# A change to a kernel

A Trainium2 kernel in raw Bass. Each change is traced through the code before it is run; then its result is given, and at the end why.

## The inputs

From the reference program:

~~~python
D_MODEL = 1024
BATCH = 1
SEQ = 1024
DEPTH = 2
DEC_BATCH = 8
DEC_SEQ = 8
PAST_LEN = 2048
PAGE_SIZE = 128
HEAD_DIM = 64
N_HEADS_A = 8
N_KV_A = 2
N_HEADS_B = 8
N_KV_B = 8
N_ATTN_HEADS = N_HEADS_A + N_HEADS_B
WINDOW_A = 128
DILATED_BRANCHES = ((128, 1), (512, 4), (2048, 16))
WINDOW_B = 2048
BLK = 128
POOL_WINDOWS = (2, 4, 8, 16)
N_POOL_GROUPS = 4
POOL_GROUP = D_MODEL // N_POOL_GROUPS
POOL_CTX = 15
D_FF = 4 * D_MODEL
N_ATTN_LAYERS = (DEPTH + 1) // 2
N_POOL_LAYERS = DEPTH // 2
RMS_EPS = 1e-6
NEG = -1e30
Q_A = N_HEADS_A * HEAD_DIM
Q_B = N_HEADS_B * HEAD_DIM
KV_A_W = N_KV_A * HEAD_DIM
KV_B_W = N_KV_B * HEAD_DIM
D_IN = Q_A + Q_B + 2 * KV_A_W + 2 * KV_B_W
D_MIX = Q_A + Q_B
kernel_name = "hybrid_swa_sink_dilated_pool_decoder_step"
_drawn_inputs = setup_inputs
def setup_inputs(seed: int = 0) -> dict:
    key = jax.random.key(seed)
    ks = jax.random.split(key, 16)
    nrm = jax.random.normal
    f32 = jnp.float32
    buf_a = min(WINDOW_A, PAST_LEN)
    buf_b = min(WINDOW_B, PAST_LEN)
    return {
        'x_prompt': nrm(ks[0], (BATCH, SEQ, D_MODEL), f32),
        'x_sample': nrm(ks[1], (DEC_BATCH, DEC_SEQ, D_MODEL), f32),
        'cache_a_k': nrm(ks[2], (N_ATTN_LAYERS, DEC_BATCH, buf_a, N_KV_A, HEAD_DIM), f32),
        'cache_a_v': nrm(ks[3], (N_ATTN_LAYERS, DEC_BATCH, buf_a, N_KV_A, HEAD_DIM), f32),
        'cache_b_k': nrm(ks[4], (N_ATTN_LAYERS, DEC_BATCH, buf_b, N_KV_B, HEAD_DIM), f32),
        'cache_b_v': nrm(ks[5], (N_ATTN_LAYERS, DEC_BATCH, buf_b, N_KV_B, HEAD_DIM), f32),
        'state_pool': nrm(ks[6], (N_POOL_LAYERS, DEC_BATCH, POOL_CTX, D_MODEL), f32),
        'norm_g': 1.0 + 0.05 * nrm(ks[7], (DEPTH, 4, D_MODEL), f32),
        'attn_w_in': nrm(ks[8], (N_ATTN_LAYERS, D_MODEL, D_IN), f32) * D_MODEL ** -0.5,
        'attn_w_out': nrm(ks[9], (N_ATTN_LAYERS, D_MIX, D_MODEL), f32) * D_MIX ** -0.5,
        'attn_sinks': 0.5 * nrm(ks[10], (N_ATTN_LAYERS, N_HEADS_A), f32),
        'pool_w': nrm(ks[11], (N_POOL_LAYERS, N_POOL_GROUPS, POOL_GROUP, POOL_GROUP), f32) * POOL_GROUP ** -0.5,
        'pool_scale': 1.0 + 0.1 * nrm(ks[12], (N_POOL_LAYERS, D_MODEL), f32),
        'mlp_w1': nrm(ks[13], (DEPTH, D_MODEL, D_FF), f32) * D_MODEL ** -0.5,
        'mlp_w2': nrm(ks[14], (DEPTH, D_FF, D_MODEL), f32) * D_FF ** -0.5,
    }
def setup_inputs(seed=0):
    import zlib
    import numpy as np
    out = dict(_drawn_inputs(seed))
    spreads = {}
    factors = {}
    for name, (base, spread) in spreads.items():
        noise = np.random.default_rng([zlib.crc32(name.encode()), seed]).standard_normal(out[name].shape)
        drawn = base * np.exp(spread * noise) if base else spread * noise
        out[name] = __import__('jax').numpy.asarray(drawn.astype(out[name].dtype))
    for name, factor in factors.items():
        out[name] = (out[name] * factor).astype(out[name].dtype)
    return out
~~~

## The kernel

This version passes the check below. Parts that the changes do not touch are left out, as marked.

~~~python
from contextlib import ExitStack
import numpy as np
import concourse.bass as bass
from concourse import mybir
F32 = mybir.dt.float32
F32R = mybir.dt.float32r
ALU = mybir.AluOpType
ACT = mybir.ActivationFunctionType
AX = mybir.AxisListType
P = 128
D = 1024
KT = D // P
# ... lines 13 to 15 left out
NS = NB * NQ
TOK = SEQ + NS
PT = SEQ // P
NT = PT + 1
TOKEN_CHUNKS = ((0, 384), (384, 384), (768, 320))
HD = 64
NH = 8
# ... lines 23 to 35 left out
CT = FAR_TILES + NEAR_TILES
def tile_start(t):
    return t * P if t < PT else TOK - P
def new_columns(t):
    return (slice(t * P, (t + 1) * P), slice(0, P)) if t < PT else (slice(SEQ, TOK), slice(P - NS, P))
def slope(n):
    return 2.0 ** (-8.0 * (n + 1) / 16)
def branch_bias(dist, n):
    count = sum(((dist >= 0) & (dist <= w) & (dist % d == 0)).astype(np.float64) for w, d in BRANCHES)
# ... lines 45 to 47 left out
def shape_constants():
    q = np.arange(P)[:, None]
    prompt_a = np.stack([window_bias(P + q - np.arange(2 * P), h) for h in range(NH)], 1)
    prompt_b = np.stack([branch_bias(SEQ - P + q - np.arange(SEQ), NH + h) for h in range(NH)], 1)
    prompt = np.concatenate([np.maximum(x * 8, NEG).reshape(P, -1) for x in (prompt_a, prompt_b)], 1)
    rows = np.empty((CT, P), np.int64)
    p = np.arange(P)
    for t in range(FAR_TILES):
        rows[t] = 16 * (16 * t + p // 8) + p % 8
    for t in range(NEAR_TILES):
        rows[FAR_TILES + t] = FAR + t * P + p
    sample_b = np.zeros((P, CT * P + NQ))
    sample_a = np.zeros((NH * NQ, P + NQ))
    new = np.arange(NQ)
    for h in range(NH):
        for i in range(NQ):
            sample_b[32 * (h // 2) + NQ * (h % 2) + i] = np.concatenate(
                [branch_bias(PAST + i - rows.ravel(), NH + h), branch_bias(i - new, NH + h)])
            sample_a[NQ * h + i] = np.concatenate([window_bias(P + i - p, h), window_bias(i - new, h)])
    pool = np.zeros((P, 4, 3, P), np.float32)
    pool_own = np.zeros((P, 4, NS), np.float32)
    pool_ctx = np.zeros((NB * CTX, 4, NS), np.float32)
# ... lines 70 to 97 left out
class Core:
    def __init__(self, nc, ctx):
        self.nc, self.ctx = nc, ctx
        self.stage_sems = []
        self.ps = ctx.enter_context(nc.psum_tensor("ps", [P, 8, 512], F32))
# ... lines 103 to 106 left out
    def sb(self, name, shape, dt=F32, ctx=None, side=None):
        return (ctx or self.ctx).enter_context(self.nc.sbuf_tensor(name, shape, dt, side=side))
    def sem(self, name):
        self.stage_sems.append(self.nc.alloc_semaphore(name=name))
        return self.stage_sems[-1]
# ... lines 112 to 119 left out
    def banks(self, first, n, width=512):
        return self.ps[:, first:first + n, :].rearrange("p a b -> p (a b)")[:, 0:n * 512 if width == 512 else width]
    def feature_banks(self, first):
        return self.banks(first, 2).rearrange("p (k c) -> p k c", k=KT)
def token_rows(prompt, sample, t):
    if t < PT:
        return [(slice(0, P), prompt[t * P:(t + 1) * P, :])]
    return [(slice(0, P - NS), prompt[SEQ - (P - NS):SEQ, :]), (slice(P - NS, P), sample[0:NS, :])]
# ... lines 128 to 140 left out
def root(core, pool, ms, rstd, shifted, ready, t):
    nc = core.nc
    col = slice(t, t + 1)
# ... lines 144 to 146 left out
class PostNorm:
# ... lines 148 to 160 left out
    def load(self, sp, src, t, pre=None):
# ... lines 162 to 166 left out
        for rows, piece in token_rows(*src, t):
            sp.dma_start(self.x(t)[rows, :], piece).then_inc(self.x_in[t % n], 16)
    def store(self, sp, dst, t):
        sp.wait_ge(self.added, t + 1)
        for rows, piece in stored_rows(*dst, t):
            sp.dma_start(piece, self.x(t)[rows, :]).then_inc(self.stored[t % len(self.slots)], 16)
# ... lines 173 to 216 left out
class Turned:
    def __init__(self, core, tag, xn, ps, xT_hi, xT_lo):
        self.xn, self.ps, self.xT_hi, self.xT_lo = xn, ps, xT_hi, xT_lo
        self.turned = core.sem(tag + "turned")
        self.hi_done = core.sem(tag + "hi_done")
        self.lo_done = core.sem(tag + "lo_done")
# ... lines 223 to 225 left out
    def turn(self, core, pe, pre, t):
        pe.wait_ge(pre.normed, t + 1)
        n = len(self.ps)
        if t >= n:
            pe.wait_ge(self.lo_done, t - n + 1)
        for k in range(KT):
# ... lines 232 to 234 left out
    def take_hi(self, nc, act, t):
        act.wait_ge(self.turned, t + 1)
        c, new = new_columns(t)
        nc.scalar.activation(self.xT_hi[:, :, c], self.ps[t % len(self.ps)][:, :, new], ACT.Copy).then_inc(self.hi_done, 1)
    def take_lo(self, nc, dve, t):
        dve.wait_ge(self.hi_done, t + 1)
        c, new = new_columns(t)
        nc.vector.tensor_tensor(self.xT_lo[:, :, c], self.ps[t % len(self.ps)][:, :, new],
                                self.xT_hi[:, :, c].bitcast(F32), ALU.subtract).then_inc(self.lo_done, 1)
def in_project(core, x_src, gain, w_in, xT_hi, xT_lo, qT, kaT, kbT, v, outs):
# ... lines 245 to 249 left out
    with ExitStack() as mem:
        raw = core.sb("in_raw", [P, 2, KT, W], F32, mem)
        w_hi = core.sb("in_w_hi", [P, 2, KT, W], F32R, mem)
        w_lo = core.sb("in_w_lo", [P, 2, KT, W], F32R, mem)
# ... lines 254 to 256 left out
        x = qT[:, 0:xs, 0:D]
        xn = qT[:, xs:xs + 2, 0:D]
        x_in = [core.sem(f"in_x_in{s}") for s in range(xs)]
        pre = PreNorm(core, "in_pre_", qT[:, xs + 2, 0:D], qT[:, xs + 3, 0:D])
        tn = Turned(core, "in_x_", xn, [core.feature_banks(2 + 2 * i) for i in range(2)], xT_hi, xT_lo)
        raw_in = [core.sem(f"in_raw_in{s}") for s in range(2)]
        hi_done = core.sem("in_hi_done")
        lo_done = core.sem("in_lo_done")
# ... lines 265 to 272 left out
        def k_store(n, t):
            rows = slice(0, P) if t < PT else slice(P - NS, P)
            if n == 0:
                if t < PT - 1:
                    return None
                return (outs["prompt_a_k"] if t < PT else outs["sample_a_k"])[:, :], rows, slice(0, P)
            c = (n - 1) * W
            dst = outs["prompt_b_k"][t * P:(t + 1) * P, c:c + W] if t < PT else outs["sample_b_k"][:, c:c + W]
            return dst, rows, slice(0, W)
        stored_before = {}
        count = [0] * ks
        for i in range(NK * NT):
            stored_before[i] = count[i % ks]
            count[i % ks] += k_store(i // NT, i % NT) is not None
        arrived = [16 * sum(4 if chunks[j] < 2 else 1 for j in range(n % 2, n + 1, 2)) for n in range(len(chunks))]
        with nc.Block() as block:
            @block.sync
            def _(sp):
                def load_x(t):
                    if t >= xs:
                        sp.wait_ge(pre.normed, t - xs + 1)
                    for rows, src in token_rows(*x_src, t):
                        sp.dma_start(x[rows, t % xs, :], src).then_inc(x_in[t % xs], 16)
                load_x(0)
                sp.dma_start(pre.gain, gain.partition_broadcast(P)).then_inc(pre.gain_in, 16)
                for n, c in enumerate(chunks):
# ... lines 299 to 304 left out
                    if n >= 2:
                        sp.wait_ge(lo_done, n - 1)
# ... lines 307 to 309 left out
                    for j in range(2):
                        for half in range(2):
                            src = half * W + (2 * c + j) * HD
                            dst = (2 * j + half) * HD
                            sp.dma_start(raw[:, n % 2, :, dst:dst + HD],
                                         w_rows[:, :, src:src + HD]).then_inc(raw_in[n % 2], 16)
            @block.gpsimd
            def _(pool):
                pre.root(core, pool, 0)
                pre.root(core, pool, 1)
                for i in range(NK * NT):
# ... lines 321 to 323 left out
                    if (piece := k_store(n, t)) is not None:
                        dst, rows, cols = piece
                        pool.wait_ge(kv_taken, i + 1)
                        pool.dma_start(dst, k_rows[rows, i % ks, cols]).then_inc(k_stored[i % ks], 16)
# ... lines 328 to 337 left out
            def _(act):
                def split(n):
# ... lines 340 to 344 left out
                    nc.scalar.activation(w_hi[:, n % 2], raw[:, n % 2], ACT.Copy).then_inc(hi_done, 1)
# ... lines 346 to 352 left out
                for n in range(NKV):
                    for t in range(NT):
# ... lines 355 to 363 left out
                        if n < NK:
# ... lines 365 to 368 left out
                            op = nc.scalar.activation(k_rows[:, i % ks, :], got, ACT.Copy)
                            if n == 0:
                                op = nc.scalar.activation(v[:, t, 0:P], got[:, P:W], ACT.Copy)
                        else:
                            c = P + (n - NK) * W
                            op = nc.scalar.activation(v[:, t, c:c + W], got, ACT.Copy)
# ... lines 375 to 377 left out
                for m in range(KT):
                    act.wait_ge(q_ready, m + 1)
                    for j, (c, w) in enumerate(TOKEN_CHUNKS):
                        op = nc.scalar.activation(qT[:, m, c:c + w], core.ps[:, 3 * (m % 2) + j, 0:w], ACT.Copy)
# ... lines 382 to 386 left out
            def _(dve):
                def lo(n):
                    dve.wait_ge(hi_done, n + 1)
                    nc.vector.tensor_tensor(w_lo[:, n % 2], raw[:, n % 2], w_hi[:, n % 2].bitcast(F32),
                                            ALU.subtract).then_inc(lo_done, 1)
# ... lines 392 to 396 left out
                lo(0)
# ... lines 398 to 409 left out
                for i in range(NT):
# ... lines 411 to 414 left out
                    if i == 4:
                        lo(1)
# ... lines 417 to 419 left out
                for n in range(NK):
# ... lines 421 to 423 left out
                    lo(n + 2)
                for n in range(NK + 2, len(chunks)):
                    lo(n)
            @block.tensor
            def _(pe):
# ... lines 429 to 439 left out
                for n in range(NKV):
                    pe.wait_ge(lo_done, n + 1)
                    for t in range(NT):
                        i = n * NT + t
                        if n == 0:
                            pe.wait_ge(tn.lo_done, t + 1)
# ... lines 446 to 450 left out
                        for k in range(KT):
                            for a, b in ((xT_hi, w_hi), (xT_hi, w_lo), (xT_lo, w_hi)):
                                last = nc.tensor.matmul(core.ps[:, 6 + i % 2, 0:W], a[:, k, c:c + P], b[:, n % 2, k, :],
                                                        start=(k == 0 and b is w_hi and a is xT_hi),
                                                        stop=(k == KT - 1 and a is xT_lo))
                        last.then_inc(kv_ready, 1)
                        if 1 <= i <= NK * NT:
                            turn(i - 1)
                for m in range(KT):
                    n = NKV + m // 2
                    pe.wait_ge(lo_done, n + 1)
                    if m == 0:
                        pe.wait_ge(kT_taken, NK * NT)
                    if m >= 2:
                        pe.wait_ge(q_taken, m - 1)
                    for k in range(KT):
                        for a, b in ((w_hi, xT_hi), (w_hi, xT_lo), (w_lo, xT_hi)):
                            lhs = a[:, n % 2, k, (m % 2) * P:(m % 2 + 1) * P]
                            for j, (c, w) in enumerate(TOKEN_CHUNKS):
                                last = nc.tensor.matmul(core.ps[:, 3 * (m % 2) + j, 0:w], lhs, b[:, k, c:c + w],
                                                        start=(k == 0 and a is w_hi and b is xT_hi),
                                                        stop=(k == KT - 1 and a is w_lo))
                    last.then_inc(q_ready, 1)
def prompt_attention(core, qT, kaT, kbT, v, prompt_bias, sinks):
    nc = core.nc
    SB = 7
    LAG = 5
    WA, WB = 2 * P, SEQ
    HEADS = 2 * NH
    with ExitStack() as mem:
        bias = core.sb("pa_bias", [P, NH * (WA + WB)], F32, mem)
        bias_a = bias[:, 0:NH * WA].rearrange("p (h c) -> p h c", h=NH)
        bias_b = bias[:, NH * WA:].rearrange("p (h c) -> p h c", h=NH)
# ... lines 484 to 491 stand in the diff
        den = core.sb("pa_den", [P, PT, HEADS], F32, mem)
# ... lines 493 to 499 stand in the diff
        biased = core.sem("pa_biased")
        exped = core.sem("pa_exped")
        rden_ready = core.sem("pa_rden_ready")
        normed = core.sem("pa_normed")
        turned = core.sem("pa_turned")
        copied = [core.sem("pa_copied_act"), core.sem("pa_copied_dve")]
# ... lines 506 to 513 stand in the diff
            return j + 4 * half if j < 4 else 2 * (j - 4) + half
        def first_tile(u):
            i, j, _ = parts_of(u)
            return 0 if j >= 4 else max(0, i - 1)
        def n_tiles(u):
            return u // HEADS + 1 - first_tile(u)
        groups = [(u, g, min(2, n_tiles(u) - g)) for u in range(0, U, 2) for g in range(0, n_tiles(u), 2)]
        of_pair = {}
        for n, (u, _, _) in enumerate(groups):
            of_pair.setdefault(u, []).append(n)
        def groups_at(step):
            u = step - LAG
            mine = of_pair.get(u - u % 2, [])
            cut = (len(mine) + 1) // 2
            return mine[cut:] if u % 2 else mine[:cut]
        STEPS = U + LAG
        def turned_after(u):
            return of_pair[u - u % 2][-1] + 1
        def score_chunks(u):
            w = n_tiles(u) * P
            left = w if w <= 512 else 384 if w <= 768 else 512
            chunks = [(512 - left, 0, left)]
# ... lines 536 to 544 stand in the diff
        def split_pieces(step):
            i, at = step // HEADS, step % HEADS
            if step < 0:
                return [0, 1, 2]
            if at == NH + 1 and i + 1 < PT:
                return [3 * (i + 1), 3 * (i + 1) + 1]
            return [3 * i + 2] if at == 1 and 0 < i < PT else []
        def piece_views(n):
            i, kind = divmod(n, 3)
# ... lines 554 to 566 stand in the diff
                eng.wait_ge(scored, HEADS * (i - 1) + NH * kind)
        with nc.Block() as block:
            @block.sync
            def _(sp):
                sp.dma_start(bias[:, 0:NH * WA], prompt_bias[:, 0:NH * WA]).then_inc(tables_in[0], 16)
                sp.dma_start(sink_b[:], sinks.partition_broadcast(P)).then_inc(tables_in[0], 16)
                table_b = prompt_bias[:, NH * WA:].rearrange("p (h c) -> p h c", h=NH)
                for x, c in ((1, slice(WB - 2 * P, WB)), (2, slice(0, WB - 2 * P))):
# ... lines 575 to 588 stand in the diff
                def high_parts(step):
                    for n in split_pieces(step):
                        wait_for_scores(act, n)
                        for x, hi, lo in piece_views(n):
                            nc.scalar.activation(hi, x, ACT.Copy).then_inc(hi_done, 1)
                def copy(n):
                    _, _, k = groups[n]
                    act.wait_ge(turned, n + 1)
                    if n >= 2:
# ... lines 598 to 606 stand in the diff
                        if copier[n] == 0:
                            copy(n)
                    if step < U:
                        u = step
                        i, j, half = parts_of(u)
                        w = n_tiles(u) * P
                        act.wait_ge(biased, u + 1)
                        d = 2 * j + half
                        row = probs[:, u % SB, 0:w + (j < 4)]
                        nc.scalar.activation(row, row, ACT.Exp, bias=least[:, i, d:d + 1], scale=-1.0,
                                             accum_out=den[:, i, d:d + 1]).then_inc(exped, 1)
                    high_parts(step)
            @block.vector
            def _(dve):
                def take_outputs(u):
# ... lines 622 to 634 stand in the diff
                for step in range(STEPS + 1):
                    if step < U:
                        u = step
                        i, j, half = parts_of(u)
                        h = head(j, half)
                        d = 2 * j + half
                        w = n_tiles(u) * P
                        dve.wait_ge(scored, u + 1)
                        if u >= SB:
                            dve.wait_ge(turned, turned_after(u - SB))
                        if j < 4:
                            table, start = bias_a[:, h, WA - w:], neg_sink[:, h:h + 1]
                            nc.vector.tensor_copy(probs[:, u % SB, w:w + 1], start)
                        else:
                            if i in (0, 2) and d == NH:
                                dve.wait_ge(tables_in[1 + i // 2], 16)
                            table, start = bias_b[:, h, WB - w:], -NEG
                        nc.vector.tensor_tensor_reduce(probs[:, u % SB, 0:w], score_ps(u), table, -0.125, start,
                                                       ALU.add, ALU.min, least[:, i, d:d + 1]).then_inc(biased, 1)
                    if 1 <= step <= U:
                        i, d = divmod(step - 1, HEADS)
                        dve.wait_ge(exped, step)
                        nc.vector.reciprocal(rden[:, i, d:d + 1], den[:, i, d:d + 1]).then_inc(rden_ready, 1)
                    for n in groups_at(step):
                        if copier[n] == 1:
                            dve.wait_ge(turned, n + 1)
                            if n >= 2:
                                dve.wait_ge(multiplied, n - 1)
                            k = groups[n][2]
                            nc.vector.tensor_copy(pT[:, n % 2, 0:2 * k * P],
                                                  core.ps[:, 4 + n % 2, 0:2 * k * P]).then_inc(copied[1], 1)
                    if 1 <= step <= U:
                        dve.wait_ge(rden_ready, step)
                        row = probs[:, (step - 1) % SB, 0:n_tiles(step - 1) * P]
                        nc.vector.tensor_scalar(row, row, rden[:, i, d:d + 1], None, ALU.mult).then_inc(normed, 1)
                    u = step - LAG - 2
                    if u >= 0 and u % NH == NH - 1:
                        take_outputs(u)
                take_outputs(U - 1)
# ... lines 674 to 693 stand in the diff
                        pe.wait_ge(normed, u + 2)
                    if n >= 2:
                        wait_for_copy(n - 2)
                    for half in range(2):
                        for t in range(k):
                            c = (half * k + t) * P
                            last = nc.tensor.transpose(core.ps[:, 4 + n % 2, c:c + P],
                                                       probs[:, (u + half) % SB, (g + t) * P:(g + t + 1) * P],
                                                       core.identity[:])
                    last.then_inc(turned, 1)
                def multiply(n):
                    u, g, k = groups[n]
                    i, j, _ = parts_of(u)
                    if g == 0 and j % 4 == 0 and i > 0:
                        pe.wait_ge(o_taken, 2 * i - 1 + j // 4)
                    wait_for_copy(n)
                    for t in range(k):
                        kt = first_tile(u) + g + t
                        for half in range(2):
                            vc = half * HD if j < 4 else P + (2 * (j - 4) + half) * HD
                            c = (half * k + t) * P
                            last = nc.tensor.matmul(core.ps[half * HD:(half + 1) * HD, 6 + j // 4,
                                                            j % 4 * P:(j % 4 + 1) * P],
                                                    v[:, kt, vc:vc + HD], pT[:, n % 2, c:c + P],
# ... lines 718 to 724 stand in the diff
                        if n >= 1:
                            multiply(n - 1)
                multiply(len(groups) - 1)
def sample_attention(core, qT, kaT, kbT, v, cache, sinks, bias_b, bias_a):
    nc = core.nc
    HQ = NH * NQ
    PAIRS = NH // 2
    W = CT * P
    OWN = W + P
    RING = 3
    with ExitStack() as mem:
        kb = core.sb("sa_kb", [P, CT, 512], F32, mem)
        vb = core.sb("sa_vb", [P, 2, CT, 512], F32, mem)
        ka = core.sb("sa_ka", [P, 2, P], F32, mem)
        va = core.sb("sa_va", [P, 2, P], F32, mem)
        kT = core.sb("sa_kT", [P, CT, PAIRS, P], F32, mem)
        kT_a = core.sb("sa_kT_a", [P, P], F32, mem)
        q_b = core.sb("sa_q_b", [P, NB, PAIRS, 32], F32, mem)
        q_a = core.sb("sa_q_a", [P, NB, HQ], F32, mem)
        table_b = core.sb("sa_table_b", [P, W + NQ], F32, mem)
        table_a = core.sb("sa_table_a", [HQ, P + NQ], F32, mem)
        sink = core.sb("sa_sink", [HQ, 1], F32, mem)
        pb = core.sb("sa_pb", [P, 2, OWN], F32, mem)
        pa = core.sb("sa_pa", [HQ, 2, 2 * P], F32, mem)
        pT = core.sb("sa_pT", [P, CT + 1, P], F32, mem)
        pT_a = core.sb("sa_pT_a", [P, 2, HQ], F32, mem)
        m_cache = core.sb("sa_m_cache", [P, NB, 2], F32, mem)
        m = core.sb("sa_m", [P, NB, 2], F32, mem)
        neg_m = core.sb("sa_neg_m", [P, NB, 2], F32, mem)
        den = core.sb("sa_den", [P, NB, 5], F32, mem)
        den_sum = core.sb("sa_den_sum", [P, NB, 2], F32, mem)
        rden = core.sb("sa_rden", [P, NB, 2], F32, mem)
        o = core.sb("sa_o", [P, 2 * P], F32, mem)
# ... lines 758 to 766 left out
        scored = core.sem("sa_scored")
        cache_biased = core.sem("sa_cache_biased")
        biased = core.sem("sa_biased")
# ... lines 770 to 792 left out
        def copy_entry(copy, n):
            kind, b, x = order[n]
            if kind == "key" and x < CT:
                return copy(kT[:, x], core.ps[:, bank(n), :].rearrange("p (c k) -> p c k", c=PAIRS))
            if kind == "key":
                return copy(kT_a[:], core.ps[:, bank(n), 0:P])
            first, count = PG[x]
            if first is None:
# ... lines 801 to 803 left out
        def wait_for_entry(eng, n):
            kind, b, x = order[n]
            if kind == "key":
                eng.wait_ge(keys_turned, KG * b + x + 1)
                if b >= 1:
                    eng.wait_ge(scored, b)
# ... lines 810 to 813 left out
        score_b = core.banks(4, 3)
        score_a = core.ps[0:HQ, 7, 0:P + NQ]
        with nc.Block() as block:
            @block.sync
            def _(sp):
# ... lines 819 to 841 left out
                for h in range(NH):
# ... lines 843 to 856 left out
            def _(act):
                def copies(kind, b, count):
                    for x in range(count):
                        n = at[kind, b, x]
                        if n % 2 == 0:
                            wait_for_entry(act, n)
                            copy_entry(lambda out, in_: nc.scalar.activation(out, in_, ACT.Copy), n).then_inc(copied[0], 1)
                def exps(b):
                    act.wait_ge(negated, b + 1)
                    own = slice(W + P - NS + b * NQ, W + P - NS + (b + 1) * NQ)
                    own_a = slice(own.start - W + P, own.stop - W + P)
# ... lines 868 to 882 left out
            def _(dve):
                def copies(kind, b, count):
                    for x in range(count):
                        n = at[kind, b, x]
# ... lines 887 to 889 left out
                def softmax(b):
                    x = b % 2
                    own = slice(W + P - NS + b * NQ, W + P - NS + (b + 1) * NQ)
                    own_a = slice(own.start - W + P, own.stop - W + P)
                    dve.wait_ge(scored, b + 1)
# ... lines 895 to 902 left out
                    nc.vector.tensor_tensor_reduce(pb[:, x, own], score_b[:, W:W + NQ], table_b[:, W:W + NQ], 0.125,
                                                   m_cache[:, b, 0:1], ALU.add, ALU.max, m[:, b, 0:1]).then_inc(biased, 1)
                    nc.vector.tensor_tensor_reduce(pa[:, x, own_a], score_a[:, P:P + NQ], table_a[:, P:P + NQ], 0.125,
                                                   m_cache[0:HQ, b, 1:2], ALU.add, ALU.max,
                                                   m[0:HQ, b, 1:2]).then_inc(biased, 1)
                    dve.wait_ge(biased, 2 * (b + 1))
# ... lines 909 to 928 left out
                def o_take(b):
                    dve.wait_ge(o_turned, b + 1)
                    for half in range(2):
                        rows = slice(half * HD, (half + 1) * HD)
                        out = qT[rows, :, SEQ + b * NQ:SEQ + (b + 1) * NQ]
                        got_b = core.ps[rows, 3, 2 * P:3 * P].rearrange("p (c x) -> p c x", c=PAIRS)
                        got_a = core.ps[rows, 3, 3 * P:3 * P + HQ].rearrange("p (s j i) -> p s j i", s=2, j=PAIRS)
                        nc.vector.tensor_copy(out[:, PAIRS:, :], got_b[:, :, half * NQ:(half + 1) * NQ])
                        last = nc.vector.tensor_copy(out[:, 0:PAIRS, :], got_a[:, half])
# ... lines 938 to 941 left out
                for half in range(2):
                    rows = slice(half * HD, (half + 1) * HD)
                    for j in range(PAIRS):
                        c = half * HQ // 2 + j * NQ
                        nc.vector.tensor_copy(q_a[rows, :, c:c + NQ],
                                              qT[rows, j, SEQ:TOK].rearrange("p (b i) -> p b i", b=NB))
                        nc.vector.tensor_copy(q_b[rows, :, j, half * NQ:(half + 1) * NQ],
                                              qT[rows, PAIRS + j, SEQ:TOK].rearrange("p (b i) -> p b i", b=NB)
                                              ).then_inc(q_ready, 1)
                for b in range(NB + 2):
# ... lines 952 to 957 left out
                    if b < NB:
                        if b == 0:
                            dve.wait_ge(tables_in, 16 * (2 + NH))
# ... lines 961 to 966 left out
            def _(pe):
# ... lines 968 to 983 left out
                def score(b):
                    for n in (at["key", b, KG - 1], at["key", b, KG - 2]):
                        pe.wait_ge(*copied_by(n))
                    if b >= 1:
                        pe.wait_ge(biased, 2 * b)
                    own = slice(SEQ + b * NQ, SEQ + (b + 1) * NQ)
# ... lines 990 to 999 left out
                    nc.tensor.matmul(score_a[:, P:P + NQ], q_a[:, b, :], kaT[:, own], start=True,
                                     stop=True).then_inc(scored, 1)
                def turn_probs(b):
                    pe.wait_ge(normed, b + 1)
                    for g, (first, count) in enumerate(PG):
                        n = at["prob", b, g]
                        bank_free(n)
                        for x in range(count):
                            if first is None:
# ... lines 1009 to 1045 left out
def out_project(core, oT, w_out, x_src, x_dst, post_gain, pre_gain, xT_hi, xT_lo):
    nc = core.nc
    with ExitStack() as mem:
        o_hi = core.sb("out_o_hi", [P, 2, KT, P], F32R, mem)
        o_lo = core.sb("out_o_lo", [P, 2, KT, P], F32R, mem)
        w_hi = core.sb("out_w_hi", [P, KT, D], F32R, mem)
        w_lo = core.sb("out_w_lo", [P, KT, D], F32R, mem)
        rows = core.sb("out_rows", [P, 2, D], F32, mem)
        xn = core.sb("out_xn", [P, 2, D], F32, mem)
        gains = core.sb("out_gains", [P, 2, D], F32, mem)
        pn = PostNorm(core, "out_", [rows[:, s, :] for s in range(2)], gains[:, 0, :], core.banks(2, 2))
        pre = PreNorm(core, "out_pre_", gains[:, 1, :], core.banks(2, 2))
# ... lines 1058 to 1064 left out
        def w_pieces(k):
            if k >= KT // 2:
                return [(slice(0, P), w_out[k * P:(k + 1) * P, :])]
            return [(slice(h * HD, (h + 1) * HD), w_out[(k + 4 * h) * HD:(k + 4 * h + 1) * HD, :]) for h in range(2)]
        arrived = [16 * sum(len(w_pieces(j)) for j in range(k % 2, k + 1, 2)) for k in range(KT)]
        def y_of(t):
            return core.banks(4 + 2 * (t % 2), 2)
        def o_tile(t):
            return oT[:, :, tile_start(t):tile_start(t) + P]
        with nc.Block() as block:
            @block.sync
            def _(sp):
                for k in range(KT):
                    if k >= 2:
                        sp.wait_ge(w_lo_done, k - 1)
                    for part, src in w_pieces(k):
                        sp.dma_start(rows[part, k % 2, :], src).then_inc(raw_in[k % 2], 16)
                sp.dma_start(pn.gain, post_gain.partition_broadcast(P)).then_inc(pn.gain_in, 16)
                sp.dma_start(pre.gain, pre_gain.partition_broadcast(P)).then_inc(pre.gain_in, 16)
                sp.wait_ge(w_lo_done, KT)
# ... lines 1085 to 1092 left out
            def _(act):
                def split_o(t):
                    if t >= 2:
                        act.wait_ge(y_ready, t - 1)
                    nc.scalar.activation(o_hi[:, t % 2], o_tile(t), ACT.Copy).then_inc(o_hi_done, 1)
                for k in range(KT):
# ... lines 1099 to 1101 left out
                    nc.scalar.activation(w_hi[:, k, :], rows[:, k % 2, :], ACT.Copy).then_inc(w_hi_done, 1)
# ... lines 1103 to 1121 left out
            def _(dve):
# ... lines 1123 to 1128 left out
                for k in range(KT):
# ... lines 1130 to 1132 left out
                    nc.vector.tensor_tensor(w_lo[:, k, :], rows[:, k % 2, :], w_hi[:, k, :].bitcast(F32),
# ... lines 1134 to 1147 left out
            def _(pe):
                def multiply(t, k):
                    for a, b in ((o_hi, w_hi), (o_hi, w_lo), (o_lo, w_hi)):
                        for n in range(2):
                            last = nc.tensor.matmul(core.ps[:, 4 + 2 * (t % 2) + n, :], a[:, t % 2, k, :],
                                                    b[:, k, n * 512:(n + 1) * 512],
                                                    start=(k == 0 and a is o_hi and b is w_hi),
                                                    stop=(k == KT - 1 and a is o_lo))
                    if k == KT - 1:
                        last.then_inc(y_ready, 1)
                pe.wait_ge(o_lo_done, 2)
                for k in range(KT):
# ... lines 1160 to 1162 left out
                for t in range(2, NT):
                    pe.wait_ge(o_lo_done, t + 1)
                    pe.wait_ge(pn.scaled, t - 1)
                    for k in range(KT):
# ... lines 1167 to 1170 left out
def mlp(core, tag, xT_hi, xT_lo, w1, w2, y, x_src, x_dst, post_gain, pre_gain=None):
    nc = core.nc
    w1_rows = w1.rearrange("(k p) n -> p k n", p=P)
    with ExitStack() as mem:
# ... lines 1175 to 1180 left out
        rows = core.sb(tag + "rows", [P, 4, D], F32, mem, side="right")
        offset = nc.sbuf_top
        w1_hi = nc.alloc_sbuf_tensor_at(tag + "w1_hi", [P, 2, KT, P], F32R, offset=offset)
        w1_lo = nc.alloc_sbuf_tensor_at(tag + "w1_lo", [P, 2, KT, P], F32R, offset=offset + 2 * KT * P * 4)
        raw = core.sb(tag + "raw", [P, 2, D], F32, mem)
        raw_in = [core.sem(f"{tag}raw_in{s}") for s in range(2)]
        hi_done = core.sem(tag + "hi_done")
        lo_done = core.sem(tag + "lo_done")
# ... lines 1189 to 1197 left out
        pn = PostNorm(core, tag, [rows[:, s, :] for s in range(4)], raw[:, 0, :], core.banks(0, 2))
        pre = PreNorm(core, tag + "next_", raw[:, 1, :], core.banks(2, 2)) if pre_gain is not None else None
# ... lines 1200 to 1204 left out
        def raw_view(n):
            r = raw[:, n % 2, :]
            return r if n in (3, 4, 5, 6) else r.rearrange("p (k c) -> p k c", k=KT)
# ... lines 1208 to 1212 left out
        with nc.Block() as block:
            @block.sync
            def _(sp):
                def load(b, n, ahead=0, first=False):
                    if not first:
                        sp.wait_ge(lo_done, b * 8 + (8 * ahead + n - 1))
# ... lines 1219 to 1227 left out
                sp.wait_ge(lo_done, NBLK * 8)
# ... lines 1229 to 1249 left out
            def _(act):
                def split(b, n, ahead=0, first=False):
# ... lines 1252 to 1259 left out
                    nc.scalar.activation(split_into(n)[0], raw_view(n), ACT.Copy).then_inc(hi_done, 1)
# ... lines 1261 to 1302 left out
            def _(dve):
                def split(b, n, ahead=0):
                    dve.wait_ge(hi_done, b * 8 + (8 * ahead + n + 1))
                    hi, lo = split_into(n)
                    nc.vector.tensor_tensor(lo, raw_view(n), hi.bitcast(F32), ALU.subtract).then_inc(lo_done, 1)
# ... lines 1308 to 1352 left out
            def _(pe):
                def up(b, i, ahead=0, first=False):
                    pe.wait_ge(lo_done, b * 8 + (8 * ahead + (8 if i == 3 else i + 1)))
                    if not first:
                        pe.wait_ge(relu_done, b * 12 + (3 * (4 * ahead + i) - 3))
                    for k in range(KT):
                        for a, x in ((w1_hi, xT_hi), (w1_hi, xT_lo), (w1_lo, xT_hi)):
                            for j, (c, w) in enumerate(TOKEN_CHUNKS):
                                mm = nc.tensor.matmul(core.ps[:, 3 * (i % 2) + j, 0:w], a[:, i % 2, k, :],
                                                      x[:, k, c:c + w],
                                                      start=(k == 0 and a is w1_hi and x is xT_hi),
                                                      stop=(k == KT - 1 and a is w1_lo))
                    mm.then_inc(up_ready, 1)
                def down(b, first=False, last=False):
                    pe.wait_ge(lo_done, b * 8 + 7)
# ... lines 1368 to 1371 left out
                    for n, tiles in steps:
                        t, half = n // 2, n % 2
# ... lines 1374 to 1378 left out
                        for k in tiles:
                            for a, w in ((h_hi, w2_hi), (h_hi, w2_lo), (h_lo, w2_hi)):
                                mm = nc.tensor.matmul(core.ps[:, 6 + half, :], a[:, k, s:s + P],
                                                      w[:, k, half * 512:(half + 1) * 512],
                                                      start=(k == 0 and a is h_hi and w is w2_hi),
                                                      stop=(k == FFB - 1 and a is h_lo))
                        if FFB - 1 in tiles:
                            mm.then_inc(part_ready, 1)
# ... lines 1387 to 1400 left out
def pool_mix(core, h, x_src, x_dst, state, pool_w, pool_scale, post_gain, pre_gain, tables, prompt_pool, sample_pool,
             xT_hi, xT_lo):
    nc = core.nc
    with ExitStack() as mem:
        before = core.sb("pm_before", [NB * CTX, D], F32, mem)
# ... lines 1406 to 1408 left out
        w = core.sb("pm_w", [P, KT, 256], F32, mem)
        scale_b = core.sb("pm_scale", [P, D], F32, mem)
        yT = core.sb("pm_yT", [P, KT, TOK], F32, mem)
        z = core.sb("pm_z", [P, 2, D], F32, mem)
        xn = core.sb("pm_xn", [P, 2, D], F32, mem)
        rows = core.sb("pm_rows", [P, 2, D], F32, mem)
        gains = core.sb("pm_gains", [P, 2, D], F32, mem)
        junk = core.sb("pm_junk", [P, D], F32, mem)
        pn = PostNorm(core, "pm_", [rows[:, s, :] for s in range(2)] + [h[:, t, :] for t in range(NT - 2)],
# ... lines 1418 to 1430 left out
        def z_of(t):
            return core.banks(4 + 2 * (t % 2), 2)
        with nc.Block() as block:
# ... lines 1434 to 1467 left out
            def _(act):
                def take_pooled(t):
                    act.wait_ge(pooled, t + 1)
                    c, n = (t * P, P) if t < PT else (SEQ, NS)
                    nc.scalar.activation(yT[:, :, c:c + n], pooled_ps[:, :, 0:n], ACT.Copy).then_inc(yT_ready, 1)
# ... lines 1473 to 1512 left out
            def _(pe):
# ... lines 1514 to 1525 left out
                def pooling(t):
                    if t >= 1:
                        pe.wait_ge(yT_ready, t)
                    for f in range(KT):
                        fc, g = slice(f * P, (f + 1) * P), f // 2
                        if t == 0:
                            parts = [(h[:, 0, fc], band[:, g, 0, :])]
                        elif t < PT:
                            parts = [(h[:, t, fc], band[:, g, 1, :]), (h[HD:, t - 1, fc], band[HD:, g, 2, 0:reach])]
                        else:
                            parts = [(h[:, t, fc], own[:, g, :]), (before[:, fc], ctx[:, g, :])]
                        for j, (lhs, rhs) in enumerate(parts):
                            last = nc.tensor.matmul(pooled_ps[:, f, 0:rhs.shape[-1]], lhs, rhs, start=(j == 0),
# ... lines 1539 to 1550 left out
def build(nc, ins, tables, outs, scratch):
# ... lines 1552 to 1555 left out
    with ExitStack() as ctx:
        core = Core(nc, ctx)
        start(core, tables)
        core.end_stage()
        with ExitStack() as to_mlp0:
            with ExitStack() as attention:
                qT = core.sb("qT", [P, KT, TOK], F32, attention, side="right")
                with ExitStack() as mem:
                    kaT = core.sb("kaT", [P, TOK], F32, mem)
                    kbT = core.sb("kbT", [P, NH // 2, TOK], F32, mem)
                    v = core.sb("v", [P, NT, P + NH * HD], F32, mem)
                    with ExitStack() as inner:
                        xT_hi, xT_lo = (core.sb(n, [P, KT, TOK], F32R, inner) for n in ("a_xT_hi", "a_xT_lo"))
                        in_project(core, (xp, xs), gains[0], ins["attn_w_in"], xT_hi, xT_lo, qT, kaT, kbT, v, outs)
                        core.end_stage()
                    prompt_attention(core, qT, kaT, kbT, v, tables["prompt_bias"], ins["attn_sinks"])
                    core.end_stage()
                    sample_attention(core, qT, kaT, kbT, v, {n: ins["cache_" + n] for n in ("a_k", "a_v", "b_k", "b_v")},
                                     ins["attn_sinks"], tables["sample_bias_b"], tables["sample_bias_a"])
                    core.end_stage()
                xT_hi, xT_lo = (core.sb(n, [P, KT, TOK], F32R, to_mlp0) for n in ("m0_xT_hi", "m0_xT_lo"))
                out_project(core, qT, ins["attn_w_out"], (xp, xs), halves(x1), gains[1], gains[2], xT_hi, xT_lo)
# ... lines 1578 to 1581 left out
        xT_hi, xT_lo = (core.sb(n, [P, KT, TOK], F32R) for n in ("m1_xT_hi", "m1_xT_lo"))
# ... lines 1583 to 1588 left out
def kernel(**inputs):
# ... lines 1590 to 1592 left out
    shapes = {
        "x_prompt": (SEQ, D), "x_sample": (NS, D),
        "cache_a_k": (NB, P, P), "cache_a_v": (NB, P, P),
        "cache_b_k": (NB, PAST, NH * HD), "cache_b_v": (NB, PAST, NH * HD),
        "state_pool": (NB * CTX, D), "norm_g": (8, D), "attn_w_in": (D, 2304), "attn_w_out": (D, D),
        "attn_sinks": (NH,), "pool_w": (D, 256), "pool_scale": (D,),
# ... lines 1599 to 1601 left out
    for name, shape in shapes.items():
        arrays[name] = np.ascontiguousarray(np.asarray(inputs[name]).reshape(shape))
        ins[name] = nc.dram_tensor(name, shape, F32, kind="ExternalInput").ap()
    for name, table in shape_constants().items():
        arrays["table_" + name] = table
        tables[name] = nc.dram_tensor("table_" + name, table.shape, F32, kind="ExternalInput").ap()
    results = {
        "y_prompt": ((SEQ, D), (1, SEQ, D)), "y_sample": ((NS, D), (NB, NQ, D)),
        "prompt_a_k": ((P, P), (1, 1, P, 2, HD)), "prompt_a_v": ((P, P), (1, 1, P, 2, HD)),
        "prompt_b_k": ((SEQ, 512), (1, 1, SEQ, NH, HD)), "prompt_b_v": ((SEQ, 512), (1, 1, SEQ, NH, HD)),
        "prompt_pool": ((CTX, D), (1, 1, CTX, D)),
        "sample_a_k": ((NS, P), (1, NB, NQ, 2, HD)), "sample_a_v": ((NS, P), (1, NB, NQ, 2, HD)),
        "sample_b_k": ((NS, 512), (1, NB, NQ, NH, HD)), "sample_b_v": ((NS, 512), (1, NB, NQ, NH, HD)),
        "sample_pool": ((NB, CTX, D), (1, NB, CTX, D)),
    }
    for name, (shape, _) in results.items():
        outs[name] = nc.dram_tensor("out_" + name, shape, F32, kind="ExternalOutput").ap()
    for name in ("x1", "x2", "x3"):
        scratch[name] = nc.dram_tensor("scratch_" + name, (TOK, D), F32, kind="Internal").ap()
    build(nc, ins, tables, outs, scratch)
    r = run_bass_kernel_spmd(nc, [arrays], core_ids=[0])
    return tuple(r.results[0]["out_" + name].reshape(shape) for name, (_, shape) in results.items())
~~~

## The check

Each version is built for the chip and then run in the instruction-level simulator with its race detector on. The run must end, and the outputs must be finite and agree with the reference within bounds. A version can fail by a data race, a semaphore race, a deadlock, NaN or inf, wrong values, a read of memory that it has not written, or a refusal by the build. The simulator fills memory that was never written with NaN and refuses most reads of bytes that still belong to an earlier tile.

## Change 1, to the kernel above

~~~diff
--- before.py
+++ after.py
@@ -484,8 +484,8 @@
         sink_b = core.sb("pa_sink", [P, NH], F32, mem)
         neg_sink = core.sb("pa_neg_sink", [P, NH], F32, mem)
         k_hi, k_lo = (core.sb(name, [P, 1 + NH // 2, SEQ], F32R, mem) for name in ("pa_k_hi", "pa_k_lo"))
-        q_hi = core.sb("pa_q_hi", [P, HEADS, P], F32R, mem)
-        q_lo = core.sb("pa_q_lo", [P, HEADS, P], F32R, mem)
+        q_hi = core.sb("pa_q_hi", [P, KT, P], F32R, mem)
+        q_lo = core.sb("pa_q_lo", [P, KT, P], F32R, mem)
         probs = core.sb("pa_probs", [P, SB, SEQ], F32, mem)
         pT = core.sb("pa_pT", [P, 2, 4 * P], F32, mem)
         least = core.sb("pa_least", [P, PT, HEADS], F32, mem)
@@ -493,7 +493,6 @@
         rden = den
         tables_in = [core.sem(f"pa_tables_in{x}") for x in range(3)]
         sink_ready = core.sem("pa_sink_ready")
-        q_cleared = core.sem("pa_q_cleared")
         hi_done = core.sem("pa_hi_done")
         lo_done = core.sem("pa_lo_done")
         scored = core.sem("pa_scored")
@@ -506,8 +505,6 @@
         multiplied = core.sem("pa_multiplied")
         o_taken = core.sem("pa_o_taken")
         U = PT * HEADS
-        zeros = probs[:, 0, 0:P]
-        zeros_by_head = zeros.unsqueeze(1).to_broadcast([P, HEADS, P])
         def parts_of(u):
             return u // HEADS, u % HEADS // 2, u % 2
         def head(j, half):
@@ -536,9 +533,15 @@
             if w > left:
                 chunks.append((512, left, w - left))
             return chunks
+        def wide(u):
+            return n_tiles(u) * P > 512
+        def score_banks(u):
+            return core.banks(2 * (u % 2), 2) if wide(u) else core.banks(2 * (u // 2 % 2) + u % 2, 1)
         def score_ps(u):
             c, _, _ = score_chunks(u)[0]
-            return core.banks(2 * (u % 2), 2)[:, c:c + n_tiles(u) * P]
+            return score_banks(u)[:, c:c + n_tiles(u) * P]
+        def biased_before(u):
+            return u if wide(u) or u >= 2 and wide(u - 2) else u - 2
         copier = [int(n % 2 == 1 and u % HEADS >= NH) for n, (u, _, _) in enumerate(groups)]
         def wait_for_copy(n):
             nc.tensor.wait_ge(copied[copier[n]], copier[:n + 1].count(copier[n]))
@@ -554,13 +557,10 @@
             c = slice(i * P, (i + 1) * P)
             if kind == 0:
                 return [(kaT[:, c], k_hi[:, 0, c], k_lo[:, 0, c]), (kbT[:, :, c], k_hi[:, 1:, c], k_lo[:, 1:, c])]
-            views = []
-            for half in range(2):
-                rows = slice(half * HD, (half + 1) * HD)
-                pairs = slice(4 * (kind - 1), 4 * kind)
-                hi, lo = (x[rows].rearrange("p (j s) c -> p j s c", s=2)[:, pairs, half, :] for x in (q_hi, q_lo))
-                views.append((qT[rows, pairs, c], hi, lo))
-            return views
+            pairs = slice(4 * (kind - 1), 4 * kind)
+            return [(qT[:, pairs, c], q_hi[:, pairs, :], q_lo[:, pairs, :])]
+        def lo_pieces(n):
+            return sum(1 + (m % 3 == 0) for m in range(n))
         def wait_for_scores(eng, n):
             i, kind = divmod(n, 3)
             if kind > 0 and i > 0:
@@ -575,14 +575,13 @@
                     sp.dma_start(bias_b[:, :, c], table_b[:, :, c]).then_inc(tables_in[x], 16)
             @block.gpsimd
             def _(pool):
-                pool.wait_ge(q_cleared, 3)
                 for step in range(-1, U):
                     for n in split_pieces(step):
-                        pool.wait_ge(hi_done, 2 * (n + 1))
+                        pool.wait_ge(hi_done, lo_pieces(n + 1))
                         wait_for_scores(pool, n)
                         for x, (src, hi, lo) in enumerate(piece_views(n)):
-                            if 2 * n + x > 0:
-                                pool.wait_ge(lo_done, 2 * n + x)
+                            if lo_pieces(n) + x > 0:
+                                pool.wait_ge(lo_done, lo_pieces(n) + x)
                             nc.gpsimd.tensor_tensor(lo, src, hi.bitcast(F32), ALU.subtract).then_inc(lo_done, 1)
             @block.scalar
             def _(act):
@@ -598,9 +597,6 @@
                         act.wait_ge(multiplied, n - 1)
                     nc.scalar.activation(pT[:, n % 2, 0:2 * k * P], core.ps[:, 4 + n % 2, 0:2 * k * P],
                                          ACT.Copy).then_inc(copied[0], 1)
-                act.wait_ge(q_cleared, 1)
-                nc.scalar.activation(q_lo[:], zeros_by_head, ACT.Copy).then_inc(q_cleared, 1)
-                act.wait_ge(q_cleared, 3)
                 high_parts(-1)
                 for step in range(STEPS):
                     for n in groups_at(step):
@@ -622,13 +618,9 @@
                     i, j, _ = parts_of(u)
                     group = j // 4
                     dve.wait_ge(multiplied, turned_after(u))
-                    dve.wait_ge(lo_done, 2 * (3 * i + 2 + group))
+                    dve.wait_ge(lo_done, lo_pieces(3 * i + 2 + group))
                     nc.vector.tensor_copy(qT[:, 4 * group:4 * group + 4, i * P:(i + 1) * P],
                                           core.ps[:, 6 + group, :].rearrange("p (j c) -> p j c", j=4)).then_inc(o_taken, 1)
-                nc.vector.memset(zeros, 0.0).then_inc(q_cleared, 1)
-                dve.wait_ge(q_cleared, 1)
-                nc.vector.tensor_copy(q_hi[:], zeros_by_head).then_inc(q_cleared, 1)
-                dve.wait_ge(q_cleared, 3)
                 dve.wait_ge(tables_in[0], 32)
                 nc.vector.tensor_scalar(neg_sink[:], sink_b[:], -1.0, None, ALU.mult).then_inc(sink_ready, 1)
                 dve.wait_ge(sink_ready, 1)
@@ -674,20 +666,22 @@
             @block.tensor
             def _(pe):
                 def scores(u):
-                    i, j, half = parts_of(u)
+                    i, j, _ = parts_of(u)
                     if u % NH == 0:
-                        pe.wait_ge(lo_done, 2 * (3 * i + 2 + u // NH % 2))
-                    if u >= 2:
-                        pe.wait_ge(biased, u - 1)
+                        pe.wait_ge(lo_done, lo_pieces(3 * i + 2 + u // NH % 2))
+                    if biased_before(u) > 0:
+                        pe.wait_ge(biased, biased_before(u))
                     k0 = first_tile(u) * P
-                    d = 2 * j + half
-                    k_high, k_low = (k[:, max(0, j - 3), :] for k in (k_hi, k_lo))
-                    for q, k in ((q_hi, k_high), (q_hi, k_low), (q_lo, k_high)):
+                    kv = max(0, j - 3)
+                    for q, k in ((q_hi, k_hi), (q_hi, k_lo), (q_lo, k_hi)):
                         for c, kc, w in score_chunks(u):
-                            last = nc.tensor.matmul(core.banks(2 * (u % 2), 2)[:, c:c + w], q[:, d, :],
-                                                    k[:, k0 + kc:k0 + kc + w], start=(q is q_hi and k is k_high),
-                                                    stop=(q is q_lo))
-                    last.then_inc(scored, 1)
+                            for half in range(2):
+                                rows = slice(half * HD, (half + 1) * HD)
+                                mm = nc.tensor.matmul(score_banks(u + half)[:, c:c + w], q[rows, j, :],
+                                                      k[rows, kv, k0 + kc:k0 + kc + w],
+                                                      start=(q is q_hi and k is k_hi), stop=(q is q_lo))
+                                if q is q_lo and c + w == score_banks(u).shape[-1]:
+                                    mm.then_inc(scored, 1)
                 def turn(n):
                     u, g, k = groups[n]
                     if g == 0:
@@ -718,7 +712,7 @@
                                                     start=(g + t == 0), stop=(g + t == n_tiles(u) - 1))
                     last.then_inc(multiplied, 1)
                 for step in range(STEPS):
-                    if step < U:
+                    if step < U and step % 2 == 0:
                         scores(step)
                     for n in groups_at(step):
                         turn(n)
~~~

### Trace

1. The diff in order.
 - `q_hi`, `q_lo` shrink from `[P, HEADS, P]` to `[P, KT, P]`, that is 16 x 128 to 8 x 128.
 - `q_cleared`, `zeros` and `zeros_by_head` go.
 - `wide`, `score_banks` and `biased_before` are new. Narrow units take one bank of 0-3; wide units take two.
 - `piece_views` gives one q view of all 128 rows; `lo_pieces` counts increments.
 - Pool waits use `lo_pieces`, and its `q_cleared` wait goes.
 - ACT loses the `q_lo` clear and its waits.
 - DVE loses the memset, the copy and its waits; `take_outputs` uses `lo_pieces`.
 - PE `scores(u)` handles units u and u+1 in 64-row operands, with a new increment condition on `scored`.
 - The PE loop calls `scores` on even steps only.

2. Is every byte of the smaller q buffers written before PE reads it? The views `q_hi[:, pairs, :]` with pairs 0:4 (kind 1) and 4:8 (kind 2) cover all 8 pairs and all 128 rows. The reads `q[rows, j, :]` take j 0..7 and rows 0:64 or 64:128. No zero padding is read, so the clears are not needed. Slot 0 of `probs`, formerly zeroed, is now first written by DVE's reduce for u=0, with `tensor_copy(probs[..., w:w+1])` filling the sink column. This closes.

3. Do the counts of `lo_done` and `hi_done` agree with the views? Kind 0 yields two views and kinds 1 and 2 yield one each. `lo_pieces` gives 2, 3, 4, 6, 7, 8 for n=1..6. PE at u=0 waits for `lo_pieces(2)` = 3 (k twice, q pairs 0:4), and at u=8 for 4. At i=7, u=112 it waits for `lo_pieces(23)` = 31, and at u=120 for 32. Pool's wait for `hi_done` at n=0 is 2, and at n=1 it is 3. ACT increments once per view, so these are met exactly.

4. Can a q piece be overwritten while PE still needs it? Kind 1 of row i+1 waits for `HEADS * (i - 1) + NH * kind`, which for row 1 is 8. Units 0..7 are pairs 0..3, so pairs 0:4 are finished at count 8, provided `scored` counts one per unit. Kind 2 of row 1 waits for 16. `take_outputs` waits for `lo_pieces(3 * i + 2 + group)`, which covers Pool's read of the same qT pairs. The condition left open is the one count per unit, taken up in step 7.

5. Bank use. Narrow u=0,1 take banks 0,1; u=2,3 take 2,3; u=4,5 take 0,1 and wait for `biased` >= 2, so units 0 and 1 have been read. For u=72 (first wide), `biased_before` is 72, so every earlier unit has been read; units 72 and 73 take banks 0-1 and 2-3. For u=80, u-2=78 is wide and the wait is 80. The two halves of one `scores` call are different row tiles and never share a bank, which matches the rule on two TensorE row tiles in the Trainium skill's PSUM page. A `start` clear covers one 2 KiB bank, and each chunk of each half has its own bank, so no partial sum is lost.

6. Operands: `lhs` and `rhs` start at the same partition, 0 or 64, with K=64; the output is all 128 partitions at column tile 0. Chunk widths are at most 512 fp32. The kaT rows 0:64 and 64:128 hold the two kv heads, and `head(j, half)` gives j + 4*half for the A heads, so the halves pair correctly. Nothing illegal appears.

7. Now the increment: `if q is q_lo and c + w == score_banks(u).shape[-1]: mm.then_inc(scored, 1)`. Does it fire once per half for every unit?
 - i=0, j=0: n_tiles 1, w=128, chunk (384, 0, 128). c+w = 512 and `banks(..., 1)` has 512 columns. It fires for half 0 and half 1. 
 - i=3, j=4: n_tiles 4, w=512, chunk (0, 0, 512), sum 512. It fires.
 - i=7, j=4: n_tiles 8, w=1024, chunks (0, 0, 512) and (512, 512, 512). `banks(..., 2)` has 1024 columns; the second sum is 1024. It fires.
 - i=4, j=4: n_tiles 5, w=640. `left = w if w <= 512 else 384 if w <= 768 else 512` gives 384. Chunks are (128, 0, 384) and (512, 384, 256). The sums are 512 and 768. `wide(u)` is true, so `shape[-1]` is 1024. Neither equals it.
 - i=5: w=768, chunks (128, 0, 384), (512, 384, 384), sums 512 and 896. No.
 - i=6: w=896, chunks (0, 0, 512), (512, 512, 384), sums 512 and 896. No.

8. Could the column count be other than 1024? `banks` slices `[:, 0:n * 512 if width == 512 else width]`; n=2 and width defaults to 512, so the slice is 0:1024. `score_banks` does not narrow it further. The removed line was `last.then_inc(scored, 1)`, unconditional; no other printed line increments `scored`.

9. Follow to the end. Rows 0..3 give 64 increments; in row 4, units 64..71 (j < 4, n_tiles 2, w=256, chunk (256, 0, 256), sum 512) give 8 more, so `scored` = 72. PE at step 72 runs the matmuls for units 72 and 73 with no increment. DVE at step 72 executes `dve.wait_ge(scored, u + 1)` = 73 and stays there. PE at step 74 waits for `biased` >= 74, but `biased` is 72; it may stop even earlier on a turn needing DVE. No later increment can arrive, since PE cannot pass that wait. ACT waits for `biased` 73.

10. Remaining places: moving scores to even steps puts unit u+1 one step earlier, which no earlier-phase wait forbids. At step 5, `turn` waits for `normed` 2, which needs only units 0 and 1, already scored at step 0. At step 2 PE has no `biased` wait and writes banks 2,3, which are fresh in this stage. No cycle arises before u=72, and the in-order completion of matmuls makes half 0's increment precede half 1's.

11. Weighing: the missing `scored` increment for rows i=4, 5 and 6 of the B heads is certain on every schedule and first bites at unit 72. Buffers, banks and piece counts before it hold. The forecast is that DVE, ACT and PE wait for ever in `prompt_attention`.

Verdict before the run: it deadlocks (chance of passing: 2 in 100).

### Result

The version deadlocked.

~~~text
DeadlockException: Deadlock detected!
simulate(): machine quiescent with 31 timeline(s) still parked — deadlock:
  core 0 I-2589: parked on SemWait { wait: SyncWait { sync_type: semaphore, id: 104, ant_name: Some("pa_hi_done"), wait_mode: sem_ge_imm, wait_value: Some(22), wait_reg: None }, receive_overhead_ns: 8 }
  core 0 I-2890: parked on SemWait { wait: SyncWait { sync_type: semaphore, id: 107, ant_name: Some("pa_biased"), wait_mode: sem_ge_imm, wait_value: Some(73), wait_reg: None }, receive_overhead_ns: 8 }
  core 0 I-3746: parked on SemWait { wait: SyncWait { sync_type: semaphore, id: 106, ant_name: Some("pa_scored"), wait_mode: sem_ge_imm, wait_value: Some(73), wait_reg: None }, receive_overhead_ns: 11 }
  core 0 I-4966: parked on SemWait { wait: SyncWait { sync_type: semaphore, id: 107, ant_name: Some("pa_biased"), wait_mode: sem_ge_imm, wait_value: Some(74), wait_reg: None }, receive_overhead_ns: 29 }
[cut]
~~~

## Trying a fix

Step 7 of the trace found this fault. DVE is parked on `pa_scored` 73, ACT on `pa_biased` 73 and PE on `pa_biased` 74; Pool's `pa_hi_done` 22 is row 5's k piece, queued in ACT behind its wait. A repair can mark each unit's last chunk by score columns covered, whatever its width.

~~~diff
--- before.py
+++ after.py
@@ -681,5 +681,5 @@
                                                       k[rows, kv, k0 + kc:k0 + kc + w],
                                                       start=(q is q_hi and k is k_hi), stop=(q is q_lo))
-                                if q is q_lo and c + w == score_banks(u).shape[-1]:
+                                if q is q_lo and kc + w == n_tiles(u) * P:
                                     mm.then_inc(scored, 1)
                 def turn(n):
~~~

`kc + w` reaches `n_tiles(u) * P` only in the last chunk: 384 + 256 = 640, 384 + 384 = 768, 512 + 384 = 896, 512 + 512 = 1024, and the whole width where there is one chunk. So each half increments `scored` once per unit, 128 in all. The risk is what the deadlock hid: the switch from wide back to narrow banks at unit 80 and the values of wide rows. The wait for `biased` 80 covers the banks, so a pass is likely. Chance of passing: 90 in 100.

The patched version passed the check.

The run confirms that `scored` now reaches every count its waits ask for, and that rows 4 to 7 and the return to narrow banks raise no race and no wrong value in the simulator; the patched version was not run on a chip. The patch cures the fault, adds no wait and keeps the whole change. The printed lines show no second place with the same test.

## Why change 1 failed

The rule is plain code arithmetic: a wait above the sum of the increments that the program can give is never met. Before the change `last.then_inc(scored, 1)` stood after the loops, so each unit gave one increment whatever its chunks. A chip would hang as well, since the Trainium skill's page on debugging hangs names an unsatisfiable semaphore wait as a cause; that is not run.

The trace in hindsight. The forecast was right. Step 7 decided it, and step 9 followed it to the waits of DVE, ACT and PE that the message shows. Step 4 left open whether `scored` counts one per unit, and step 7 settled that it does not. Step 4 misnames a row: in `HEADS * (i - 1) + NH * kind` the `i` is the row of the piece itself, so the wait belongs to kind 1 of row i and not of row i+1; its counts of 8 and 16 for row 1 are right. Step 9 allowed that PE might stop earlier on a turn; the message places it at the wait of `scores(74)`. The patched version passed with only this condition changed, which bears out in the simulator what the trace held of the banks, the 64-row operands and the `lo_pieces` counts.

To carry over. When a semaphore increment inside a chunk loop becomes conditional, evaluate the condition for every tile count, partly filled last banks included, and check that it holds as often as the waits count on, here exactly once per unit. A comparison with the size of the bank view is true only where the last chunk ends at the end of that view; a comparison with the end of the data is true whatever the width.
